# A change to a kernel

A Trainium2 kernel in Tile. Each change is traced through the code before it is run; then its result is given, and at the end why.

## The inputs

From the reference program:

~~~python
D_MODEL = 1024
BATCH = 1
SEQ = 512
DEPTH = 1
CHUNK = 64
Q_BLOCK = 128
SB_HEADS = 8
SB_HEAD_DIM = 64
SB_WIDTH = SB_HEADS * SB_HEAD_DIM
SSM_WIDTH = D_MODEL // 2
SSM_GROUP = 16
SSM_GROUPS = SSM_WIDTH // SSM_GROUP
SSM_STATE = 64
DT_MIN = 1e-3
DT_MAX = 1e-1
FFN_HIDDEN = ((8 * D_MODEL // 3 + 255) // 256) * 256
IN_SPLITS = (SB_WIDTH, 2 * SB_WIDTH, 3 * SB_WIDTH, 3 * SB_WIDTH + SSM_WIDTH,
             3 * SB_WIDTH + SSM_WIDTH + D_MODEL)
IN_COLS = 3 * SB_WIDTH + SSM_WIDTH + 2 * D_MODEL
N_MOD = 6
DEEPNORM_ALPHA = (2 * DEPTH) ** 0.25
DEEPNORM_BETA = (8 * DEPTH) ** -0.25
LN_EPS = 1e-5
kernel_name = "hybrid_sb_s5_deepnorm_adaln"
_first_inputs = setup_inputs
_narrow_inputs = setup_inputs
~~~

The reference program's inputs, by name, type and shape:

~~~text
x: float32 [1, 512, 1024]
c: float32 [1, 1024]
w_ada: float32 [1, 1024, 6144]
b_ada: float32 [1, 6144]
w_in: float32 [1, 1024, 4096]
w_sb_up: float32 [1, 512, 1024]
ssm_a_re: float32 [1, 32, 64]
ssm_a_im: float32 [1, 32, 64]
ssm_log_dt: float32 [1, 32]
ssm_b_re: float32 [1, 32, 64, 16]
ssm_b_im: float32 [1, 32, 64, 16]
ssm_c_re: float32 [1, 32, 16, 64]
ssm_c_im: float32 [1, 32, 16, 64]
ssm_d: float32 [1, 512]
w_glu: float32 [1, 512, 512]
b_glu: float32 [1, 512]
w_ssm_up: float32 [1, 512, 1024]
w_out: float32 [1, 1024, 1024]
ln1_g: float32 [1, 1024]
ln1_b: float32 [1, 1024]
w_ffn_in: float32 [1, 1024, 5632]
w_ffn_out: float32 [1, 2816, 1024]
ln2_g: float32 [1, 1024]
ln2_b: float32 [1, 1024]
~~~

## The kernel

This version passes the check below. Parts that the changes do not touch are left out, as marked.

~~~python
import math
from collections import deque
from contextlib import ExitStack, contextmanager
import numpy as np
import concourse.bacc as bacc
import concourse.bass as bass
import concourse.tile as tile
from concourse import mybir
from concourse.bass_utils import run_bass_kernel_spmd
from concourse.masks import make_identity
F32 = mybir.dt.float32
F32R = mybir.dt.float32r
I32 = mybir.dt.int32
AF = mybir.ActivationFunctionType
ALU = mybir.AluOpType
P = 128
S = 512
D = 1024
KC = D // P
NT = S // P
T = 4
NQ = 16
FH = 2816
NF = FH // P
ALPHA = 2.0 ** 0.25
EPS = 1e-5
BIG = 1e30
MAGIC = 1.5 * 2.0 ** 23
def _parts(x, bits):
    out = []
    for b in bits:
        m = 2.0 ** (b - 1 - math.floor(math.log2(abs(x))))
        out.append(math.floor(x * m) / m)
        x -= out[-1]
    return out + [float(np.float32(x))]
C1, C2, C3 = _parts(2 * math.pi, (8, 10))
C23 = float(np.float32(2 * math.pi - C1))
LN2A, LN2B = _parts(math.log(2.0), (14,))
NS = 53
NRAW = 8
NHI = 4
LATER = {**{("gate", i): 1 for i in range(9, 16)}, **{("up", i): 1 for i in range(4)}, ("out", 0): 1}
GPRE = 8
KEEP = 4
CUT = 3
PL = 5
TAIL = 256
ENG = "VGVVVGVGGGGVVGGG"
XE, BE, ME, HE = "VVVV", "VVVV", "VVAVAAAV", "VVVVVVVV"
LAST = 6
FIRST = 2
ND = (NF - FIRST) // 2
class Slots:
    def __init__(self, things):
        self.free = deque(things)
    def get(self):
        return self.free.popleft()
    def put(self, *things):
        self.free.extend(things)
def _build(tc, I, out):
    nc = tc.nc
    V, G = nc.vector, nc.gpsimd
    tt, ts, stt = V.tensor_tensor, V.tensor_scalar, V.scalar_tensor_tensor
    act, acopy = nc.scalar.activation, nc.scalar.copy
    cnt = [0]
    def nm(s):
        cnt[0] += 1
        return f"{s}_{cnt[0]}"
    names = ["first", "feed", "ssm", "qkv", "later", "attn", "gates", "mix", "ffn"]
    streams = {n: 100000 * (i + 1) for i, n in enumerate(names)}
    @contextmanager
    def prio(name):
        old = tc.cur_priority
        tc.cur_priority = streams[name]
        yield
        streams[name] = tc.cur_priority
        tc.cur_priority = old
    sig, lns = [], []
    @contextmanager
    def after(instrs):
        with ExitStack() as st:
            for i in instrs:
                st.enter_context(tc.issue_after(i.ins))
            yield
    def exp_table(instrs):
        with after(instrs):
            return nc.scalar.preload_act_table_set("natural_log_exp_and_others")
    const = tc.alloc_tile_pool(name="const", bufs=1)
    wp = tc.alloc_tile_pool(name="wp", bufs=2)
    psp = tc.alloc_tile_pool(name="psp", bufs=1, space=bass.MemoryType.PSUM)
    def ct(shape, s, dt=F32):
        return const.tile(shape, dt, tag=s, name=s)
    hbuf = [ct([P, KC, S], f"h{i}", F32R) for i in range(2)]
    hpairs = [[h[:, k, :] for h in hbuf] for k in range(KC)]
    places = deque(range(NS))
    tiles = {}
    def get(dt=F32):
        i = places.popleft()
        ap = const.tile([P, 512], dt, tag=f"s{i}", name=nm(f"s{i}"))
        tiles[id(ap)] = (i, ap)
        return ap
    def put(*aps):
        for ap in aps:
            places.append(tiles.pop(id(ap))[0])
    banks = [psp.tile([P, 512], F32, tag=f"b{i}", name=f"b{i}") for i in range(8)]
    def load(o, i):
        return tc.keep_in_program_order(nc.sync.dma_start(out=o, in_=i))
    def mm(o, lhsT, rhs, start, stop, **kw):
        return nc.tensor.matmul(o, lhsT, rhs, start=start, stop=stop, skip_group_check=True, **kw)
    def mm3(o, a, b, start, stop):
        r = mm(o, a[0], b[0], start, False)
        mm(o, a[0], b[1], False, False)
        mm(o, a[1], b[0], False, stop)
        return r
    def sub(dst, a, b, eng=V):
        return eng.tensor_tensor(dst, a, b, ALU.subtract)
    def lower(l, x, h, eng):
        if eng is None:
            act(l, x, AF.Copy, scale=-1.0)
            G.dma_start(out=l, in_=x, accum_op=ALU.add)
        else:
            sub(l, x, h, eng)
    def split(x, n=512, eng=V, keep=False):
        h, l = get(F32R), get(F32R)
        acopy(h[:, :n], x[:, :n])
        lower(l[:, :n], x[:, :n], h[:, :n], eng)
        if not keep:
            put(x)
        return h, l
    def unit(view, a, b, eng=V):
        with prio("feed"):
            raw = wp.tile([P, D], F32, tag="raw", name=nm("raw"), bufs=NRAW)
            load(raw.rearrange("p (a b) -> p a b", a=a), view)
            hi = wp.tile([P, D], F32R, tag="whi", name=nm("whi"), bufs=NHI)
            lo = wp.tile([P, D], F32R, tag="wlo", name=nm("wlo"), bufs=NHI)
            acopy(hi, raw)
            lower(lo, raw, hi, eng)
        return hi.rearrange("p (a b) -> p a b", a=a), lo.rearrange("p (a b) -> p a b", a=a)
    def slot_unit(view, a, b, eng=V):
        raw = wp.tile([P, D], F32, tag="raw", name=nm("raw"), bufs=NRAW)
        load(raw.rearrange("p (a b) -> p a b", a=a), view)
        return [split(raw[:, h * 512:(h + 1) * 512], 512, eng, keep=True) for h in range(2)]
    def bc(ap, shape, axes):
        for a in axes:
            ap = ap.unsqueeze(a)
        return ap.to_broadcast(shape)
    rows128 = lambda ap: ap.rearrange("(k p) n -> p k n", p=P)
    w_in, w_glu, w_up, w_sb = rows128(I["w_in"]), rows128(I["w_glu"]), rows128(I["w_ssm_up"]), rows128(I["w_sb_up"])
    w_o, w_f, w_d, w_ada = rows128(I["w_out"]), rows128(I["w_ffn_in"]), rows128(I["w_ffn_out"]), rows128(I["w_ada"])
    cv = ct([P, KC], "cv")
    bfm = ct([P, 48], "bfm")
    xs = [[get(), get()] for _ in range(NT)]
    spar_, sbc_ = get(), [get(), get()]
    spar = spar_[:, 0:64]
    with prio("first"):
        for i in range(NT):
            for j in range(2):
                load(xs[i][j], I["x"][i * P:(i + 1) * P, j * 512:(j + 1) * 512])
            if i == 1:
                load(cv, I["c_t"])
                load(bfm, I["b_ada_t"])
                load(spar, I["ssm_s"])
    nc.scalar.preload_act_table_set("natural_log_exp_and_others")
    ident = ct([P, P], "ident")
    make_identity(nc, ident)
    ones = ct([P, P], "ones")
    G.memset(ones, 1.0)
    cst = ct([P, 5], "cst")
    V.memset(cst[:, 0:1], 1.0)
    V.memset(cst[:, 1:2], EPS)
    V.memset(cst[:, 2:3], math.pi / 2)
    V.memset(cst[:, 3:4], -math.pi / 2)
    V.memset(cst[:, 4:5], 0.0)
    one_c, eps_c, hpi_c, nhpi_c, zero_c = (cst[:, i:i + 1] for i in range(5))
    ca = ct([P, KC], "ca")
    caz = ct([P, KC, 32], "caz")
    V.memset(caz, 0.0)
    act(ca, cv, AF.Exp, scale=-1.0)
    V.tensor_scalar_add(ca, ca, 1.0)
    V.reciprocal(ca, ca)
    V.tensor_mul(ca, ca, cv)
    V.tensor_copy(caz[:, :, 0:1], ca.unsqueeze(2))
    for j in (1, 4):
        V.tensor_scalar_add(bfm[:, j * 8:j * 8 + 8], bfm[:, j * 8:j * 8 + 8], 1.0)
    bview = bfm.rearrange("p (j k) -> p j k", j=6)
    def ada_acc(dst, src, n, init=None):
        m = D // n
        for k in range(KC):
            if k % m == 0:
                raw = wp.tile([P, D], F32, tag="raw", name=nm("ra"), bufs=NRAW).rearrange("p (k n) -> p k n", k=m)
                load(raw, src[:, k:k + m, :])
            r_ = raw[:, k % m, :]
            if k == 0 and init is None:
                ts(dst, r_, ca[:, 0:1], None, ALU.mult)
            else:
                stt(dst, r_, ca[:, k:k + 1], init if k == 0 else dst, ALU.mult, ALU.add)
    def ada_gate(j, i, dst):
        col = j * D + i * 256
        G.memset(dst, 0.0)
        load(dst[0:1, :], I["b_ada"][0:1, col:col + 256])
        ada_acc(dst, w_ada[:, :, col:col + 256], 256, dst)
    def ada_gate_pe(j, i, dst):
        col = j * D + i * 256
        G.memset(dst, 0.0)
        load(dst[0:1, :], I["b_ada"][0:1, col:col + 256])
        o = bk.get()
        for k0 in (0, 4):
            raw = wp.tile([P, D], F32, tag="raw", name=nm("ra"), bufs=NRAW).rearrange("p (k n) -> p k n", k=4)
            load(raw, w_ada[:, k0:k0 + 4, col:col + 256])
            for g in range(4):
                mm(o[32 * g:32 * g + 32, 0:256], caz[:, k0 + g, :], raw[:, g, :], k0 == 0, k0 == 4, tile_position=(0, 32 * g))
        tt(dst, o[:, 0:256], dst, ALU.add)
        bk.put(o)
    def bcast(name):
        g = []
        for i in range(2):
            x_ = get()
            load(x_, I[name][0:1, i * 512:(i + 1) * 512].partition_broadcast(P))
            g.append(x_)
        return g
    def norm_stats(halves, pre=()):
        st = wp.tile([P, 4, 6], F32, tag="st", name=nm("st"), bufs=4)
        mv = wp.tile([P, 4], F32, tag="mv", name=nm("mv"), bufs=8)
        for i, x in enumerate(halves):
            V.bn_stats(st[:, i, :], x)
        V.bn_aggr(mv[:, 0:2], st[:, 0:len(halves)].rearrange("p a b -> p (a b)"))
        with after(pre):
            act(mv[:, 2:3], mv[:, 1:2], AF.Ln, bias=eps_c)
            lns.append(act(mv[:, 2:3], mv[:, 2:3], AF.Exp, scale=-0.5))
        stt(mv[:, 3:4], mv[:, 0:1], -1.0, mv[:, 2:3], ALU.mult, ALU.mult)
        return mv[:, 0:1], mv[:, 2:3], mv[:, 3:4]
    def cols(slot, widths):
        o, r = 0, []
        for w in widths:
            r.append(slot[:, o:o + w])
            o += w
        assert o <= 512
        return r
    with prio("first"):
        stats = [norm_stats(x) for x in xs]
        for j in range(2):
            for i in range(NT):
                mu, rstd, nmr = stats[i]
                if j:
                    act(xs[i][j], xs[i][j], AF.Identity, bias=nmr, scale=rstd)
                else:
                    ts(xs[i][j], xs[i][j], mu, rstd, ALU.subtract, ALU.mult)
        pu, pq = banks[0:4], banks[4:6]
        hT = hpairs
    mods = {}
    ws_ = {}
    def prep(kc):
        with prio("first"):
            if kc < 2 or kc % 2 == 0:
                n = 1 if kc < 2 else 2
                raws = {}
                kk = KC // n
                for m in range(2):
                    for k in range(0, KC, kk):
                        raw = wp.tile([P, D], F32, tag=("whi", "wlo")[m], name=nm("wa"), bufs=NHI)
                        raws[k, m] = raw.rearrange("p (k n) -> p k n", n=n * P)
                for k in range(0, KC, step := kk // 2 if n == 1 else kk):
                    for m in range(2):
                        k1 = k - k % kk
                        load(raws[k1, m][:, k - k1:k - k1 + step], w_ada[:, k:k + step, m * D + kc * P:m * D + (kc + n) * P])
                pa = banks[6]
                nk = KC * n // 2
                for k in range(nk):
                    for g in range(4):
                        k_ = k if n == 2 else (g % 2) * nk + k
                        r = k_ % kk
                        mm(pa[32 * g:32 * g + 32, 0:P], caz[:, k_, :], raws[k_ - r, g // 2][:, r, g % n * P:g % n * P + P],
                           k == 0, k == nk - 1, tile_position=(0, 32 * g))
                ac = get()
# ... lines 275 to 294 left out
            for i in range(NT):
                nc.tensor.transpose(tp[:, i * P:(i + 1) * P], xs[i][kc // 4][:, (kc % 4) * P:(kc % 4 + 1) * P], ident)
            h = hT[kc]
            hf = get()
# ... lines 299 to 304 left out
            if kc % 4 == 3:
                put(*[x[kc // 4] for x in xs])
            ws_[kc] = wu_, wq_
    def ramp(kc):
        if kc + 1 < KC:
            prep(kc + 1)
        with prio("first"):
            (wu_, wq_), h = ws_.pop(kc), hT[kc]
            f, l = kc == 0, kc == KC - 1
            for m in range(T):
                tok = [a.rearrange("p (j l) -> p l j", l=T)[:, m, :] for a in h]
                mm3(pu[m], tok, wu_, f, l)
            for m in range(2):
                mm3(pq[m], [a[:, m * P:(m + 1) * P] for a in wq_], h, f, l)
            put(*wu_, *wq_)
# ... lines 320 to 322 left out
    def rounded(e, n, x, by, less=0.0):
        e.tensor_scalar(n, x, by, less, ALU.mult, ALU.subtract)
        e.tensor_scalar(n, n, MAGIC, MAGIC, ALU.add, ALU.subtract)
    def reduce_angle(e, p_, n, parts, less=0.125):
        rounded(e, n, p_, 1.0 / (2 * math.pi), less)
        for c in parts:
            e.scalar_tensor_tensor(p_, n, -c, p_, ALU.mult, ALU.add)
# ... lines 330 to 343 left out
    def sincos(sn, cs, a):
        for o, b in ((sn, nhpi_c), (cs, zero_c)):
            act(o, a, AF.Abs, bias=b)
            sins.append(act(o, o, AF.Sin, scale=-1.0, bias=hpi_c))
# ... lines 348 to 428 left out
    def fbank():
        fcnt[0] += 1
        return banks[6 + fcnt[0] % 2]
    def fm_one(view, h, K=KC, o=None, eng=V):
        w = unit(view, K, P, eng) if K == KC else view
        o = fbank() if o is None else o
        for kc in range(K):
            mm3(o, [x[:, kc, :] for x in w], h[kc], kc == 0, kc == K - 1)
        return o
    qT, kT, vT = ([get() for _ in range(4)] for _ in range(3))
    gm_acc, sf_acc = [], []
    gpre = [get() for _ in range(GPRE)]
    gs, gb = [], []
    def evac_q(p_, i, dst, scale):
        with prio("feed"):
            act(dst[i], p_, AF.Copy, scale=scale)
    U = [get() for _ in range(4)]
    with prio("first"):
        for l in range(T):
            for s in range(4):
                src = pu[l][:, s * P:(s + 1) * P].rearrange("p (q c) -> p q c", q=4)
                dst = U[s].rearrange("p (q l c) -> p q l c", q=4, l=T)[:, :, l, :]
                acopy(dst, src) if s % 2 else V.tensor_copy(dst, src)
    for m in range(2):
        evac_q(pq[m], m, qT, 0.125)
    bk = Slots(banks[0:6])
    sA, sB = slice(0, 64), slice(64, 128)
    def cmul_part(dst, x, y, z, w, op, nl, eng=V):
        a_, b_ = get(), get()
        a, b = (x_[:, :64 * nl].rearrange("p (q l c) -> p q l c", q=4, l=nl) for x_ in (a_, b_))
        eng.tensor_tensor(a, x, y, ALU.mult)
        eng.tensor_tensor(b, z, w, ALU.mult)
        eng.tensor_tensor(dst[sA][..., 0, :], a[sA], b[sA], op)
        eng.tensor_tensor(dst[sB][..., 1, :], a[sB], b[sB], op)
        put(a_, b_)
    def ssm_slice(s):
        q4 = slice(4 * s, 4 * s + 4)
        sn, cs = tabs[s]
        shb = [P, 4, T, 16]
        bl_ = [get(), get()]
        bl = [x.rearrange("p (q l g c) -> p q l g c", q=4, l=T, g=2) for x in bl_]
        for x in bl_:
            G.memset(x, 0.0)
        wr_, wi_ = bc(wbr[:, q4], shb, [3]), bc(wbi[:, q4], shb, [3])
        br_, bi_ = bc(b_re[:, q4], shb, [2]), bc(b_im[:, q4], shb, [2])
        cmul_part(bl[0], wr_, br_, wi_, bi_, ALU.subtract, T)
        cmul_part(bl[1], wr_, bi_, wi_, br_, ALU.add, T)
        LT = []
        for i in range(2):
            pt = bk.get()
            for q in range(4):
                nc.tensor.transpose(pt[:, q * P:(q + 1) * P], bl[i][:, q].rearrange("p l g c -> p (l g c)"), ident)
            LT.append(get())
            acopy(LT[i], pt)
            bk.put(pt)
        pt = bk.get()
        for q in range(4):
            nc.tensor.transpose(pt[:, q * P:(q + 1) * P], U[s][:, q * P:(q + 1) * P], ident)
        UT = get()
        acopy(UT, pt)
        bk.put(pt)
        put(U[s])
        shc = [P, 4, 5, 16]
        ce = []
        for i in range(2):
            x_ = wp.tile([P, D], F32, tag="raw", name=nm("ce"), bufs=NRAW)[:, 0:640]
            G.memset(x_, 0.0)
            ce.append(x_.rearrange("p (q l g c) -> p q l g c", q=4, l=5, g=2))
        l5 = [bc(x[:, q4, 0:5], shc, [3]) for x in (lre, lim, nre, nim)]
        cr_, ci_ = bc(c_re[:, q4], shc, [2]), bc(c_im[:, q4], shc, [2])
        cmul_part(ce[0], l5[0], cr_, l5[1], ci_, ALU.subtract, 5, G)
        cmul_part(ce[1], l5[3], cr_, l5[2], ci_, ALU.add, 5, G)
        pd = bk.get()
        bb = [get(), get()]
        for i in range(2):
            acopy(bb[i].rearrange("p (q l c) -> p q l c", q=4, l=T),
                  bc(bl[i][:, :, T - 1].rearrange("p q g c -> p q (g c)"), [P, 4, T, 32], [2]))
        put(*bl_)
        for q in range(4):
            for i in range(2):
                mm(pd[:, q * P:(q + 1) * P], bb[i][:, q * P:(q + 1) * P],
                   ce[i][:, q, 0:T].rearrange("p l g c -> p (l g c)"), i == 0 and q == 0, i == 1)
        put(*bb)
        Dm = get()
        G.memset(Dm, 0.0)
        D3 = as4(Dm)
        for l in range(T):
            rows = slice(32 * l, 32 * l + 32)
            acopy(D3[rows, :, 32 * l:P], as4(pd)[rows, :, 0:P - 32 * l])
        bk.put(pd)
        for q in range(4):
            stt(D3[:, q, :], ident, dsk[:, 4 * s + q:4 * s + q + 1], D3[:, q, :], ALU.mult, ALU.add)
        Sre, Sim = bk.get(), bk.get()
        for q in range(4):
            qs = slice(q * P, (q + 1) * P)
            mm(Sre[:, qs], LT[0][:, qs], UT[:, qs], q == 0, True)
            mm(Sim[:, qs], LT[1][:, qs], UT[:, qs], q == 0, True)
        put(*LT)
        rt = get()
        acopy(as4(rt), bc(mg[:, q4, 4], [P, 4, P], [2]))
        V.memset(as4(rt)[:, :, 0:1], 0.0)
        b1, b2, b3, b4 = (get() for _ in range(4))
        g1, g2, g3, g4 = b1, b2, b3, b4
        tt(g1, Sre, cs, ALU.mult)
        tt(g2, Sim, sn, ALU.mult)
        tt(g1, g1, g2, ALU.add)
        tt(g3, Sim, cs, ALU.mult)
        tt(g4, Sre, sn, ALU.mult)
        tt(g3, g3, g4, ALU.subtract)
        bk.put(Sre, Sim)
        V.tensor_tensor_scan(g2, rt, g1, 0.0, ALU.mult, ALU.add)
        V.tensor_tensor_scan(g4, rt, g3, 0.0, ALU.mult, ALU.add)
        xr, xi = get(), get()
        V.memset(as4(xr)[:, :, 0:1], 0.0)
        V.memset(as4(xi)[:, :, 0:1], 0.0)
# ... lines 544 to 550 left out
        py = bk.get()
        for q in range(4):
            qs = slice(q * P, (q + 1) * P)
            mm(py[:, qs], xr[:, qs], ce[0][:, q, 1:5].rearrange("p l g c -> p (l g c)"), q == 0, False)
            mm(py[:, qs], xi[:, qs], ce[1][:, q, 1:5].rearrange("p l g c -> p (l g c)"), False, False)
            mm(py[:, qs], UT[:, qs], Dm[:, qs], False, True)
        put(xr, xi, UT, Dm)
        y_ = get()
        acopy(y_.rearrange("p (l q c) -> p l q c", l=T, q=4), py.rearrange("p (q l c) -> p l q c", q=4, l=T))
        bk.put(py)
        return y_
    def qk_tile(i):
        o = fm_one(w_in[:, :, 256 + P * i:256 + P + P * i], hT, eng=None)
        if i < 2:
            evac_q(o, 2 + i, qT, 0.125)
        else:
            evac_q(o, i - 2, kT, 1.0)
    def v_tiles(i):
        us = [unit(w_in[:, k:k + 4, 1024 + 256 * i:1280 + 256 * i], 4, 256, None) for k in (0, 4)]
        for m2 in range(2):
            o = fbank()
            for m in range(2):
                tk = slice((2 * m2 + m) * P, (2 * m2 + m + 1) * P)
                for kc in range(KC):
                    mm3(o[:, m * 256:(m + 1) * 256], [a[:, tk] for a in hT[kc]],
                        [x[:, kc % 4, :] for x in us[kc // 4]], kc == 0 and m == 0, kc == KC - 1)
            with prio("feed"):
                for h in range(2):
                    acopy(vT[2 * i + h].rearrange("p (k c) -> p k c", k=NT)[:, 2 * m2:2 * m2 + 2, :],
                          o.rearrange("p (m c) -> p m c", m=2)[:, :, h * P:(h + 1) * P])
    def gate_w(i):
        col = (3072, 2048)[i // 8] + P * (i % 8)
        return w_in[:, :, col:col + P]
    glu_w = [w_glu[:, :, 128 * m:128 * m + 256] for m in (0, 2)]
    up_w = [[w[:, :, 256 * i:256 * i + 256] for w in (w_up, w_sb)] for i in range(4)]
    def gate_tile(i, eng):
        lst = (gs, gb)[i // 8]
        o = fm_one(gate_w(i), hT, eng=eng)
        with prio("feed"):
            g = gpre.pop(0) if gpre else get()
            acopy(g, o)
        lst.append(g)
    with prio("ssm"):
        ys = []
    dense = [lambda i=i: qk_tile(i) for i in range(6)] + [lambda i=i: v_tiles(i) for i in range(2)]
    for s in range(4):
        with prio("ssm"):
            ys.append(ssm_slice(s))
        with prio("qkv"):
            for f in dense[2 * s:2 * s + 2]:
                f()
    put(spar_, *sbc_, *spp)
    HALVES = [(0, [(384, [(0, 0, 256), (1, 256, 128)])]),
              (256, [(512, [(0, 0, 256), (1, 256, 256)]), (384, [(2, 0, 256), (3, 256, 128)])])]
    HEAD = slice(0, 64), slice(64, 128)
    attnT = []
    last_exp = []
    def half_head(a, q_, k_, kl, vs, at, q0, layout, Z):
        rows = HEAD[a]
        q2_, k2_ = q_[a], k_[a]
        first = lambda kb: max(q0, kb * P)
        loc = {kb: (i, o, w) for i, (n, bl) in enumerate(layout) for kb, o, w in bl}
        kbs = sorted(loc)
        for kb in kbs:
            i, o, w = loc[kb]
            ks, qs = slice(kb * P, kb * P + P), slice(first(kb), q0 + 256)
            oz = Z[i][:, o:o + w]
            mm(oz, k2_[:, ks], q2_[:, qs], o == 0, False)
            mm(oz, kl[a][:, ks], q2_[:, qs], False, False)
        twice = lambda x: x.unsqueeze(1).to_broadcast([P, 2, x.shape[-1]])
        blocks = [z.rearrange("p (b c) -> p b c", c=256) for z in Z]
        mm(blocks[-1][:, :, 0:P], bigI, twice(negtri), False, False)
        L = []
        for i, (n, bl) in enumerate(layout):
            e = get()
            ef = e[:, :n]
            ts(ef, Z[i][:, :n], 40.0, None, ALU.min)
            act(ef, ef, AF.Exp)
            act(ef, ef, AF.Ln, bias=one_c)
            tt(ef, Z[i][:, :n], ef, ALU.max)
            L.append(split(e, n))
        for i, (n, bl) in enumerate(layout):
            for l in L[i]:
                mm(Z[i][:, :n], negtri, l[:, :n], False, False)
        for p_ in range(2):
            last = L[-1][p_]
            if len(Z) > 1:
                mm(Z[0][:, 0:256], negones, L[0][p_][:, 256:512], False, False)
                mm(blocks[0], negones, twice(last[:, 0:256]), False, False)
                mm(blocks[0][:, :, P:256], negones, twice(last[:, 256:384]), False, p_ == 1)
            mm(Z[-1][:, P:256], negones, last[:, 256:384], False, p_ == 1)
        for l in L:
            put(*l)
        W = []
        for i, (n, bl) in enumerate(layout):
            e = get()
            last_exp.append(act(e[:, :n], Z[i][:, :n], AF.Exp))
            W.append(split(e, n, G))
        pa = Z[0][:, 0:256]
        for kb in kbs:
            i, o, w = loc[kb]
            vt = vs[a][:, kb * P:(kb + 1) * P]
# ... lines 653 to 660 left out
    def later(at):
        with prio("later"):
            for _ in range(LATER.get(at, 0)):
                i = len(pieces)
                pieces.append(at)
                if i % 2 == 0:
                    (gm_acc if i < 4 else sf_acc).append(get())
                if i < 4:
                    ada_gate(2, i, gm_acc[i // 2][:, i % 2 * 256:i % 2 * 256 + 256])
                    continue
                j = i - 4
                ada_acc(sf_acc[j // 2][:, j % 2 * 256:j % 2 * 256 + 256], w_ada[:, :, 3 * D + j * 256:3 * D + j * 256 + 256], 256)
# ... lines 673 to 708 left out
    with prio("mix"):
        for y_ in ys:
# ... lines 711 to 713 left out
            for l in range(T):
                nc.tensor.transpose(pt[:, l * P:(l + 1) * P], y_[:, l * P:(l + 1) * P], ident)
            x_ = get()
            acopy(x_.rearrange("p (j l) -> p l j", l=T), pt.rearrange("p (l j) -> p l j", l=T))
            bk.put(pt)
            put(y_)
            yT.append(x_)
    def sigmoid(o, i, **kw):
        with after(gelus + crit):
            sig.append(act(o, i, AF.Sigmoid, **kw))
# ... lines 724 to 801 left out
        def ln1_block(i):
            tk = slice(i * P, (i + 1) * P)
            z = []
            for h in range(2):
                p_ = po[i][h]
                z_ = get()
                tt(z_, p_, gmx[h], ALU.mult)
                bk.put(p_)
                if h:
                    (V, G)[XE[i] == "G"].tensor_tensor(z_, xr[i][h], z_, ALU.add)
                else:
                    stt(z_, xr[i][h], ALPHA, z_, ALU.mult, ALU.add)
                put(xr[i][h])
                z.append(z_)
            mu, rstd, nmr = norm_stats(z, [pre])
            act(z[1], z[1], AF.Identity, bias=nmr, scale=rstd)
            tt(z[1], z[1], l1g[1], ALU.mult)
            (V, G)[BE[i] == "G"].tensor_tensor(z[1], z[1], l1b[1], ALU.add)
            stt(z[0], z[0], mu, l1g[0], ALU.subtract, ALU.mult)
            stt(z[0], z[0], rstd, l1b[0], ALU.mult, ALU.add)
            x1.append(z)
            mu, rstd, nmr = norm_stats(z, [pre])
            for h in range(2):
                n1 = get()
                if h:
                    act(n1, z[h], AF.Identity, bias=nmr, scale=rstd)
                else:
                    ts(n1, z[h], rstd, nmr, ALU.mult, ALU.add)
                tp = bk.get()
                for k in range(4):
                    nc.tensor.transpose(tp[:, k * P:(k + 1) * P], n1[:, k * P:(k + 1) * P], ident)
                for k in range(4):
                    kc = 4 * h + k
                    ks = slice(k * P, (k + 1) * P)
                    if ME[2 * i + h] == "V":
                        ts(n1[:, ks], tp[:, ks], sfx[:, 1, kc:kc + 1], sfx[:, 0, kc:kc + 1], ALU.mult, ALU.add)
                    else:
                        act(n1[:, ks], tp[:, ks], AF.Identity, bias=sfx[:, 0, kc:kc + 1], scale=sfx[:, 1, kc:kc + 1])
                bk.put(tp)
                src = n1.rearrange("p (k n) -> p k n", k=4)
                hi, lo = (x[:, 4 * h:4 * h + 4, tk] for x in hbuf)
                acopy(hi, src)
                sub(lo, src, hi, (V, G)[HE[2 * i + h] == "G"])
                hf[h, i] = n1
        proj([0, 1])
        ps = bk.get()
        for j in range(16):
            mm(ps[:, j:j + 1], sf_acc[j // 4][:, j % 4 * P:j % 4 * P + P], ones[:, 0:1], j == 0, True)
        sfx = ct([P, 2, KC], "sfx")
        tt(sfx, ps[:, 0:16].rearrange("p (j k) -> p j k", j=2), bview[:, 3:5, :], ALU.add)
        bk.put(ps)
        put(*sf_acc)
        proj([2, 3])
        for x in mg2:
            put(*x)
        for k in range(KEEP):
            for x in wo[k]:
                put(*x)
        for i in range(NT):
            with prio("first"):
                ln1_block(i)
        put(*l1g, *l1b, *gmx)
    with prio("ffn"):
        first, wx = [], []
        for i in range(FIRST):
            for c in (0, FH):
                view = w_f[:, :, c + P * i:c + P * i + P]
                if len(first) < 2:
                    w = unit(view, KC, P, None)
                    w = [[x[:, k, :] for x in w] for k in range(KC)]
                else:
                    pair = slot_unit(view, KC, P, None)
                    wx += pair
                    w = [[x[:, k % 4 * P:k % 4 * P + P] for x in pair[k // 4]] for k in range(KC)]
                first.append(w)
        part = [get() for _ in range(FIRST)]
        def first_half(n0):
            ts_ = slice(n0, n0 + 256)
            for i in range(FIRST):
                o = bk.get()
                for c in range(2):
                    for kc in range(KC):
                        mm3(o[:, 256 * c:256 * c + 256], first[2 * i + c][kc], [x[:, ts_] for x in h2[kc]],
                            kc == 0 and c == 0, kc == KC - 1)
                g = part[i][:, ts_]
                with after(lns[-1:]):
                    act(g, o[:, 0:256], AF.Silu)
                tt(g, o[:, 256:512], g, ALU.mult)
                bk.put(o)
        half = lambda k0, n0: [[x[:, n0:n0 + 256] for x in h2[k]] for k in range(k0, k0 + 4)]
        def piece(dp, c, k0):
            with prio("feed"):
                raw = wp.tile([P, D], F32, tag="raw", name=nm("raw"), bufs=NRAW)
                col = c + P * (FIRST + 2 * dp)
                load(raw.rearrange("p (a b) -> p a b", a=4), w_f[:, k0:k0 + 4, col:col + 256])
            return raw
        def plus(x, y):
            with prio("feed"):
                r = wp.tile([P, D], F32, tag="raw", name=nm("raw"), bufs=NRAW)
                tt(r, x, y, ALU.add)
            return r
        def operand(x, eng=V):
            with prio("feed"):
                hi = wp.tile([P, D], F32R, tag="whi", name=nm("whi"), bufs=NHI)
                lo = wp.tile([P, D], F32R, tag="wlo", name=nm("wlo"), bufs=NHI)
                acopy(hi, x)
                lower(lo, x, hi, eng)
            return hi, lo
        def product(o, x, h, first, eng=V):
            w = operand(x, eng)
            for q in range(2):
                for k in range(4):
                    cs = slice(k * 256 + q * P, k * 256 + q * P + P)
                    mm3(o[:, q * 256:q * 256 + 256], [x_[:, cs] for x_ in w], h[k], first and q == 0 and k == 0, k == 3)
        def split_h(fs, scale=1.0):
            r = []
            for kp in range(2):
                h, l = get(F32R), get(F32R)
                held.extend((h, l))
                for j, f in enumerate(fs):
                    src = f.rearrange("p (k n) -> p k n", k=4)[:, 2 * kp:2 * kp + 2]
                    h_, l_ = (x.rearrange("p (k n) -> p k n", k=2)[:, :, j * P:(j + 1) * P] for x in (h, l))
                    act(h_, src, AF.Copy, scale=scale)
                    stt(l_, src, scale, h_, ALU.mult, ALU.subtract)
                r += [[x[:, k * 256:k * 256 + 256] for x in (h, l)] for k in range(2)]
            return r
        held = []
        def combine():
            hN, hM, hB, hD = [], [], [], []
            for j in range(2):
                n, m, t, u = (get() for _ in range(4))
                sub(n, hf[0, j], hf[0, j + 2])
                tt(m, hf[1, j + 2], n, ALU.add)
                sub(t, hf[1, j + 2], hf[0, j + 2])
                sub(u, m, hf[1, j])
                put(*(hf[h, i] for h in range(2) for i in (j, j + 2)))
                for l, x_ in zip((hN, hM, hB, hD), (n, m, t, u)):
                    l.append(x_)
            r = split_h(hN), split_h(hM, -1.0), split_h(hB), split_h(hD)
            put(*hN, *hM, *hB, *hD)
            return r
        dps = [{} for _ in range(ND)]
        silus = []
        def silu(x):
            with after(lns[-1:]):
                silus.append(act(x, x, AF.Silu))
        def p_x1(dp):
            d = dps[dp]
            d["a"], d["c"] = piece(dp, 0, 0), None
            d["X"], d["c1"] = bk.get(), get()
            product(d["X"], d["a"], half(0, 0), True, None if dp < 2 else V)
            acopy(d["c1"], d["X"])
        def p_b(dp):
            d = dps[dp]
            d["b"] = piece(dp, 0, 4)
            o = bk.get()
            product(o, d["b"], half(4, 0), True, None if dp < 2 else V)
            tt(d["c1"], o, d["c1"], ALU.add)
            bk.put(o)
            silu(d["c1"])
        gfx = [get(), get()]
        for j in range(4):
            ada_gate_pe(5, j, gfx[j // 2][:, j % 2 * 256:j % 2 * 256 + 256])
        for j in range(2):
            p_ = bk.get()
            mm(p_, ones, gfx[j], True, True)
            act(gfx[j], p_, AF.Identity, bias=one_c)
            bk.put(p_)
        first_half(0)
        for dp in range(2):
            p_x1(dp)
        for dp in range(2):
            p_b(dp)
        first_half(256)
        hN, hM, hB, hD = combine()
        for x in wx:
            put(*x)
        acts, spent = [], []
        for g in part:
            h_ = split(g)
            acts.append(lambda m, h_=h_: [x[:, m * P:(m + 1) * P] for x in h_])
            spent.append(list(h_))
        for dp in range(ND):
            d, nxt = dps[dp], 2 <= dp + 1 < ND
            c_, d_ = piece(dp, FH, 0), piece(dp, FH, 4)
            s1 = plus(c_, d_)
            s2 = plus(s1, d["a"])
            product(d["X"], s2, hM, False)
            v = get()
            acopy(v, d["X"])
            y = bk.get()
            product(y, s1, hN, True)
            product(d["X"], plus(d["a"], c_), hB, False)
            w = get()
            acopy(w, d["X"])
            tt(w, y, w, ALU.add)
            if nxt:
                p_x1(dp + 1)
            product(d["X"], d_, hD, False)
            stt(d["c1"], d["X"], -1.0, d["c1"], ALU.mult, ALU.mult)
            bk.put(d["X"])
            if nxt:
                p_b(dp + 1)
            product(y, plus(s2, d["b"]), half(4, 256), False)
            tt(v, y, v, ALU.add)
            bk.put(y)
            silu(v)
            stt(v, w, -1.0, v, ALU.mult, ALU.mult)
            put(w)
            d["f"] = d["c1"], v
        put(*held)
        def parts(dp):
            h_ = [split(f) for f in dps[dp]["f"]]
            for q in range(2):
                acts.append(lambda m, q=q: [x[:, q * 256 + m % 2 * P:q * 256 + m % 2 * P + P] for x in h_[m // 2]])
            spent.extend([[], [x for y in h_ for x in y]])
        with after(silus[-1:]):
            for m in range(NT):
                for h in range(2):
                    act(x1[m][h], x1[m][h], AF.Copy, scale=ALPHA)
        pf = [[bk.get(), bk.get()] for i in range(NT)]
        for kc in range(NF - LAST):
            if kc == len(acts):
                parts((kc - FIRST) // 2)
            w = unit(w_d[:, kc:kc + 1, :], 1, D)
            for m in range(NT):
                for h in range(2):
                    mm3(pf[m][h], acts[kc](m),
                        [x[:, 0, h * 512:(h + 1) * 512] for x in w], kc == 0, False)
            put(*spent[kc])
        l2g, l2b = bcast("ln2_g"), bcast("ln2_b")
        order, ws = [], {}
        for kc in range(NF - LAST, NF):
            if kc == len(acts):
                parts((kc - FIRST) // 2)
            view = w_d[:, kc:kc + 1, :]
            if kc < NF - NHI:
                ws[kc] = slot_unit(view, 1, D)
                order.append(kc)
            else:
                w = unit(view, 1, D)
                ws[kc] = [[x[:, 0, h * 512:(h + 1) * 512] for x in w] for h in range(2)]
                order.insert(kc - NF + NHI if kc < NF - 1 else LAST, kc)
        pre = exp_table(silus[-1:])
        zl, tail = get(), slice(512 - TAIL, 512)
        tt(zl[:, tail], pf[NT - 1][1][:, tail], gfx[1][:, tail], ALU.mult)
        tt(zl[:, tail], zl[:, tail], x1[NT - 1][1][:, tail], ALU.add)
        for m in range(NT):
            end = m == NT - 1
            z = [get(), zl if end else get()]
            pieces = [(0, 0, 512)] + ([(1, 0, 512 - TAIL), (1, 512 - TAIL, TAIL)] if end else [(1, 0, 512)])
            for h, c0, n in pieces:
                p_ = (pf[0][0] if c0 else pf[m][h])[:, c0:c0 + n]
                for kc in order:
                    mm3(p_, acts[kc](m),
                        [x[:, c0:c0 + n] for x in ws[kc][h]], c0 > 0 and kc == order[0], kc == order[-1])
            for h, c0, n in pieces:
                z_, p_ = z[h][:, c0:c0 + n], (pf[0][0] if c0 else pf[m][h])[:, c0:c0 + n]
                if c0:
                    tt(p_, p_, gfx[h][:, c0:c0 + n], ALU.mult)
                    tt(z_, p_, z_, ALU.add)
                else:
                    tt(z_, p_, gfx[h][:, c0:c0 + n], ALU.mult)
                    tt(z_, z_, x1[m][h][:, c0:c0 + n], ALU.add)
            mu, rstd, nmr = norm_stats([z[h][:, c0:c0 + n] for h, c0, n in pieces], [pre])
            if not end:
                for h in range(2):
                    act(z[h], z[h], AF.Identity, bias=nmr, scale=rstd)
                    tt(z[h], z[h], l2g[h], ALU.mult)
                    G.tensor_tensor(z[h], z[h], l2b[h], ALU.add)
# ... lines 1072 to 1083 left out
    psp.release()
    wp.release()
    const.release()
def _arrays(inputs):
# ... lines 1088 to 1092 left out
    dsk = np.tile(g["ssm_d"][0].reshape(NQ, 32).T, (T, 1))
    bc = [pairs(g["ssm_b_re"][0]), pairs(g["ssm_b_im"][0]),
          pairs(g["ssm_c_re"][0].transpose(0, 2, 1)), pairs(g["ssm_c_im"][0].transpose(0, 2, 1))]
    return {
        "x": c(g["x"][0]),
        "c_t": c(g["c"][0].reshape(KC, P).T),
# ... lines 1099 to 1116 left out
def kernel(**inputs):
    arrays = _arrays(inputs)
    nc = bacc.Bacc("TRN2", target_bir_lowering=False, num_devices=1)
    I = {n: nc.dram_tensor(n, a.shape, mybir.dt.from_np(a.dtype), kind="ExternalInput").ap() for n, a in arrays.items()}
    out = nc.dram_tensor("out", (S, D), F32, kind="ExternalOutput").ap()
    with tile.TileContext(nc, schedule_with_timeline_sim=True) as tc:
        _build(tc, I, out)
    r = run_bass_kernel_spmd(nc, [arrays], core_ids=[0])
    return r.results[0]["out"].reshape(1, S, D)
~~~

## The check

Each version is built for the chip and then run in the instruction-level simulator with its race detector on. The run must end, and the outputs must be finite and agree with the reference within bounds. A version can fail by a data race, a semaphore race, a deadlock, NaN or inf, wrong values, a read of memory that it has not written, or a refusal by the build. The simulator fills memory that was never written with NaN and refuses most reads of bytes that still belong to an earlier tile. Tile gives a tile its slot at its first write; tiles of one tag take their slots in the order in which the code first writes them, while other ready work may be reordered; a deadlock over slots is found when the kernel is built.

## Change 1, to the kernel above

~~~diff
--- before.py
+++ after.py
@@ -103,6 +103,11 @@
         for ap in aps:
             places.append(tiles.pop(id(ap))[0])
     banks = [psp.tile([P, 512], F32, tag=f"b{i}", name=f"b{i}") for i in range(8)]
+    pieces_of = {"w": deque(range(4)), "ra": deque([4, 5]), "ce": deque([6, 7])}
+    def piece_of(kind, name):
+        i = pieces_of[kind][0]
+        pieces_of[kind].rotate(-1)
+        return wp.tile([P, D], F32, tag=f"raw{i}", name=nm(name), bufs=1)
     def load(o, i):
         return tc.keep_in_program_order(nc.sync.dma_start(out=o, in_=i))
     def mm(o, lhsT, rhs, start, stop, **kw):
@@ -129,7 +134,7 @@
         return h, l
     def unit(view, a, b, eng=V):
         with prio("feed"):
-            raw = wp.tile([P, D], F32, tag="raw", name=nm("raw"), bufs=NRAW)
+            raw = piece_of("w", "raw")
             load(raw.rearrange("p (a b) -> p a b", a=a), view)
             hi = wp.tile([P, D], F32R, tag="whi", name=nm("whi"), bufs=NHI)
             lo = wp.tile([P, D], F32R, tag="wlo", name=nm("wlo"), bufs=NHI)
@@ -137,7 +142,7 @@
             lower(lo, raw, hi, eng)
         return hi.rearrange("p (a b) -> p a b", a=a), lo.rearrange("p (a b) -> p a b", a=a)
     def slot_unit(view, a, b, eng=V):
-        raw = wp.tile([P, D], F32, tag="raw", name=nm("raw"), bufs=NRAW)
+        raw = piece_of("w", "raw")
         load(raw.rearrange("p (a b) -> p a b", a=a), view)
         return [split(raw[:, h * 512:(h + 1) * 512], 512, eng, keep=True) for h in range(2)]
     def bc(ap, shape, axes):
@@ -187,7 +192,7 @@
         m = D // n
         for k in range(KC):
             if k % m == 0:
-                raw = wp.tile([P, D], F32, tag="raw", name=nm("ra"), bufs=NRAW).rearrange("p (k n) -> p k n", k=m)
+                raw = piece_of("ra", "ra").rearrange("p (k n) -> p k n", k=m)
                 load(raw, src[:, k:k + m, :])
             r_ = raw[:, k % m, :]
             if k == 0 and init is None:
@@ -205,7 +210,7 @@
         load(dst[0:1, :], I["b_ada"][0:1, col:col + 256])
         o = bk.get()
         for k0 in (0, 4):
-            raw = wp.tile([P, D], F32, tag="raw", name=nm("ra"), bufs=NRAW).rearrange("p (k n) -> p k n", k=4)
+            raw = piece_of("ra", "ra").rearrange("p (k n) -> p k n", k=4)
             load(raw, w_ada[:, k0:k0 + 4, col:col + 256])
             for g in range(4):
                 mm(o[32 * g:32 * g + 32, 0:256], caz[:, k0 + g, :], raw[:, g, :], k0 == 0, k0 == 4, tile_position=(0, 32 * g))
@@ -491,7 +496,7 @@
         shc = [P, 4, 5, 16]
         ce = []
         for i in range(2):
-            x_ = wp.tile([P, D], F32, tag="raw", name=nm("ce"), bufs=NRAW)[:, 0:640]
+            x_ = piece_of("ce", "ce")[:, 0:640]
             G.memset(x_, 0.0)
             ce.append(x_.rearrange("p (q l g c) -> p q l g c", q=4, l=5, g=2))
         l5 = [bc(x[:, q4, 0:5], shc, [3]) for x in (lre, lim, nre, nim)]
@@ -600,6 +605,7 @@
             for f in dense[2 * s:2 * s + 2]:
                 f()
     put(spar_, *sbc_, *spp)
+    pieces_of["w"].extend([6, 7])
     HALVES = [(0, [(384, [(0, 0, 256), (1, 256, 128)])]),
               (256, [(512, [(0, 0, 256), (1, 256, 256)]), (384, [(2, 0, 256), (3, 256, 128)])])]
     HEAD = slice(0, 64), slice(64, 128)
@@ -861,6 +867,7 @@
             with prio("first"):
                 ln1_block(i)
         put(*l1g, *l1b, *gmx)
+    pieces_of["w"] = pieces_of["ra"] = deque(range(NRAW))
     with prio("ffn"):
         first, wx = [], []
         for i in range(FIRST):
@@ -891,13 +898,13 @@
         half = lambda k0, n0: [[x[:, n0:n0 + 256] for x in h2[k]] for k in range(k0, k0 + 4)]
         def piece(dp, c, k0):
             with prio("feed"):
-                raw = wp.tile([P, D], F32, tag="raw", name=nm("raw"), bufs=NRAW)
+                raw = piece_of("w", "raw")
                 col = c + P * (FIRST + 2 * dp)
                 load(raw.rearrange("p (a b) -> p a b", a=4), w_f[:, k0:k0 + 4, col:col + 256])
             return raw
         def plus(x, y):
             with prio("feed"):
-                r = wp.tile([P, D], F32, tag="raw", name=nm("raw"), bufs=NRAW)
+                r = piece_of("w", "raw")
                 tt(r, x, y, ALU.add)
             return r
         def operand(x, eng=V):
~~~

### Trace

1. The hunks, in diff order.
 - `pieces_of` and `piece_of`: eight tags `raw0` to `raw7` in `wp`, each `bufs=1`, shape [128, 1024] F32. Kind "w" has 0–3, "ra" has 4–5, "ce" has 6–7. Each call takes the head of a deque and rotates it.
 - `unit` and `slot_unit`: raw tile from kind "w".
 - `ada_acc` and `ada_gate_pe`: raw tile from kind "ra".
 - `ssm_slice`: the two `ce` tiles from kind "ce".
 - After `put(spar_, *sbc_, *spp)`: kind "w" gains 6 and 7.
 - Before the `ffn` stream: "w" and "ra" become one shared `deque(range(NRAW))`, 0 to 7.
 - `piece` and `plus`: raw tile from kind "w".

2. Space. Eight slots of 1024 × 4 = 4096 bytes under one tag become eight tags of one such slot: 32 KiB per partition both ways. Every `tag="raw"` allocation in the printed lines is replaced. Whether an omitted range holds another cannot be seen. On the printed lines nothing grows.

3. Names. Does `pieces_of` or `piece_of` collide with `pieces` in `later`, `pieces` in the tail, or `piece(dp, c, k0)`? The spellings differ, and `piece_of` is a closure of `_build` defined before its first call. `rotate(-1)` moves the head to the back, so successive calls give 0, 1, 2, 3, 0 and so on. The double assignment binds both keys to the same deque object, so in the `ffn` part the two kinds advance one common counter. Closed.

4. Semantics that change. Before, a new tile could take whichever of eight slots was free. Now allocation n of a rotation must take one named slot, hence must wait for the release of the particular tile that had it last. A release depends on all accessors of that tile. The question for every place is therefore: does any accessor of the old tile come at or after the first write of the new one?

5. `unit` on four tags. The raw tile is written by `load`, then read by `acopy(hi, raw)` and `lower(lo, raw, hi, eng)`. Both readers are coded inside the same call, before the fifth tile's load. They need slots of `whi` and `wlo`, which are freed by matmuls of earlier units. First trip raw0; fifth trip raw0 again, after both readers of the first. No reader of the old tile lies behind the new load. Closed. `slot_unit` reads its raw tile in `split` of each half with `keep=True`, again inside the call.

6. `ada_acc` on raw4 and raw5. With n = 256, m = 4: loads at k = 0 and k = 4, two tiles, each read by four `stt` (or one `ts` and three `stt`) before the next is requested. The next call takes raw4 after those readers. No tile is carried out of the call, so this place is sound.

7. `ce` on raw6 and raw7. Slice 0 writes both by `G.memset` and `cmul_part`, and its last readers are the `py` matmuls of slice 0. Slice 1's memsets come later in code and wait for those matmuls. Slice 0's printed matmuls need nothing from slice 1. Part of `ssm_slice` is left out, but its `ce` reads in `py` are printed. After slice 3, "w" may use 6 and 7; those loads follow the last `py` in code. Does the dead space in columns 640 to 1023 matter? Only `[:, 0:640]` is used and memset. Closed.

8. `ffn`, counted by hand from the reset deque, allocation n taking tag n mod 8.
 - The loop over `FIRST = 2` and `(0, FH)` gives two `unit` and two `slot_unit`: n = 0, 1, 2, 3.
 - `ada_gate_pe(5, j, ...)` for j = 0 to 3 allocates for k0 = 0 and 4: n = 4 to 11, on tags 4, 5, 6, 7, 0, 1, 2, 3.
 - `first_half` allocates none.
 - `p_x1(0)`: `d["a"]` is n = 12, raw4. `p_x1(1)`: n = 13, raw5.
 - `p_b(0)`: `d["b"]` is n = 14, raw6. `p_b(1)`: n = 15, raw7.
 `product` calls `operand`, which uses `whi` and `wlo`, so it takes no number.

9. First trip of `for dp in range(ND)`, dp = 0. `nxt` is false since 2 <= 1 fails.
 - `c_` is n = 16, raw0; `d_` is n = 17, raw1.
 - `s1 = plus(c_, d_)` is n = 18, raw2.
 - `s2 = plus(s1, d["a"])` is n = 19, raw3.
 - `product(d["X"], plus(d["a"], c_), hB, False)` makes n = 20, tag 20 mod 8 = 4, raw4.
 The holder of raw4 is n = 12, which is `d["a"]` of dp = 0.

10. Inside that `plus`: `tt(r, x, y, ALU.add)` with x = `d["a"]`. The write of `r` is its first write, so it needs the only slot of raw4. That slot is freed when every accessor of `d["a"]` is done, and this same `tt` reads `d["a"]`. The instruction waits for itself. Could `d["a"]` be released earlier? No, the read is in the instruction itself. Could another slot serve? No, `bufs=1`. Could a reordering help? No, the dependence is one instruction on its own operand.

11. The old version at the same point holds a0, a1, b0, b1, `c_`, `d_`, `s1`, `s2`: eight tiles. There `s1` is last read in `product(y, s1, hN, True)`, coded just before, so its slot can go to n = 20. The passing code is thus consistent with the count, and the fixed rotation is what removes that choice.

12. Remaining places. `plus(s2, d["b"])` for dp = 0 is n = 21, raw5, held by a1 (n = 13), which is read only at dp = 1, after n = 21 in code. The stream cannot reach a1's last reader without n = 21 producing `y` first under tag order: a second blockage of the same sort.

13. Weighing. The earlier phases close in steps 5 to 7. The self-wait of step 10 does not depend on schedule, and step 12 adds to it. Since a slot cycle is found while the kernel is built, the forecast is a deadlock at build, before any values or races can appear.

Verdict before the run: it deadlocks (chance of passing: 2 in 100).

### Result

The version deadlocked.

~~~text
DeadlockException: Deadlock detected!
Tile raw_794_4954 (needed by I-4955, InstDMACopy from kernel.py::112) is waiting for a slot of tag 'raw6' of pool 'wp' (bufs=1); all of that tag's slots are held by raw_742_4555.
Tile raw_785_4859 (needed by I-4860, InstTensorTensor from kernel.py::908) is waiting for a slot of tag 'raw4' of pool 'wp' (bufs=1); all of that tag's slots are held by raw_734_4489.
Tile raw_791_4921 (needed by I-4922, InstTensorTensor from kernel.py::908) is waiting for a slot of tag 'raw5' of pool 'wp' (bufs=1); all of that tag's slots are held by raw_738_4522.
If the tiles on a line above must be live at the same time, raise bufs= for their tag or give some of them another tag.
  line 1129, in kernel: with tile.TileContext(nc, schedule_with_timeline_sim=True) as tc:
~~~

## Trying a fix

Steps 10 and 12 found it: raw_785 waits on raw_734 (raw4), raw_791 on raw_738 (raw5). The raw6 line follows: raw_794, dp 1's `c_`, needs raw_742, dp 0's `d["b"]`, read by raw_791's `plus`. The repair must assign tags by lifetime within the same eight.

~~~diff
--- before.py
+++ after.py
@@ -897,7 +897,7 @@
                 bk.put(o)
         half = lambda k0, n0: [[x[:, n0:n0 + 256] for x in h2[k]] for k in range(k0, k0 + 4)]
-        def piece(dp, c, k0):
+        def piece(dp, c, k0, kind="w"):
             with prio("feed"):
-                raw = piece_of("w", "raw")
+                raw = piece_of(kind, "raw")
                 col = c + P * (FIRST + 2 * dp)
                 load(raw.rearrange("p (a b) -> p a b", a=4), w_f[:, k0:k0 + 4, col:col + 256])
@@ -955,5 +955,5 @@
         def p_x1(dp):
             d = dps[dp]
-            d["a"], d["c"] = piece(dp, 0, 0), None
+            d["a"], d["c"] = piece(dp, 0, 0, "a"), None
             d["X"], d["c1"] = bk.get(), get()
             product(d["X"], d["a"], half(0, 0), True, None if dp < 2 else V)
@@ -961,5 +961,5 @@
         def p_b(dp):
             d = dps[dp]
-            d["b"] = piece(dp, 0, 4)
+            d["b"] = piece(dp, 0, 4, "b")
             o = bk.get()
             product(o, d["b"], half(4, 0), True, None if dp < 2 else V)
@@ -970,4 +970,5 @@
         for j in range(4):
             ada_gate_pe(5, j, gfx[j // 2][:, j % 2 * 256:j % 2 * 256 + 256])
+        pieces_of.update(a=deque([0, 1]), b=deque([2, 3]), w=deque([4, 5, 6, 7, 6, 4]))
         for j in range(2):
             p_ = bk.get()
@@ -1017,4 +1018,5 @@
             put(w)
             d["f"] = d["c1"], v
+        pieces_of["w"] = deque(range(NRAW))
         put(*held)
         def parts(dp):
~~~

Each trip takes six "w" tiles: `c_`, `d_`, `s1`, `s2` on 4, 5, 6, 7, then `d["a"] + c_` on 6 after `s1`'s last reader, and `s2 + d["b"]` on 4 after `c_`'s. Pairs 0, 1 and 2, 3 return to `a` and `b` two trips later, after their readers. Space is unchanged. The risk is a phase slip of the repeating deque or a fault in omitted lines; every printed slot wait now points backward in code. Chance of passing: 91 in 100.

The patched version passed the check.

The patched version passed, which confirms that the three waits are gone and that no fault behind them shows in the check; it was not run on a chip. The patch cures the fault for the check and keeps the one-slot tags. It gives up free choice among eight slots: the next trip's `c_` must wait for the readers of `s2 + d["b"]` on `raw4`. The last reset of "w" was not tested alone.

## Why change 1 failed

In a one-slot tag, a first write waits until all accessors of the tag's previous tile are done, so the tag cannot pass to a tile whose first write reads the holder, or produces or frees something that any remaining reader of the holder needs. The rule rests on `bufs=1` and the held slots in the message. Before the change, eight interchangeable slots let `plus(d["a"], c_)` use the slot of `s1`.

On a chip. The build stops while the instructions are being ordered, so no program exists and nothing reaches a chip.

The trace in hindsight. The forecast was right, and by the true cause. Steps 8 to 10 decided it: they put allocation 20 on the tag of its own operand.

Step 12 names the right tag and holder but a false link: "without n=21 producing `y` first under tag order". Its "read only at dp = 1, after n = 21 in code" is also false: the call `p_x1(1)`, before the loop, already reads that `a` through `operand`, and only the later reads hold the slot. Allocation 21 writes the sum `r`, and the last reader of dp 1's `a` does not need `y`. It needs dp 1's `c_`, allocation 22 on `raw6`, held by dp 0's `b`, which allocation 21 reads. So "a second blockage of the same sort" is also false: it is a cycle through two tags, not a self-wait. The patched version has neither cycle.

Steps 2 and 7 noted left-out lines; the finding did not rest on them.

To carry over. When a shared tag with several buffers is replaced by a fixed rotation of one-slot tags, number the allocations through the live ranges. Check that no tile lands on a tag whose holder is read by the tile's own first write or by anything that waits on it.
